# A change to a kernel

A Trainium2 kernel in raw Bass. Each change is traced through the code before it is run; then its result is given, and at the end why.

## The inputs

From the reference program:

~~~python
D_MODEL = 1024
BATCH = 1
SEQ = 256
DEPTH = 2
N_MIXERS = 3
PLE_DIM = 256
D_FF = 4 * D_MODEL
RMS_EPS = 1e-6
SC_WIDTH = 3
ATTN_HEAD_DIM = 128
ATTN_HEADS_PER_GROUP = D_MODEL // ATTN_HEAD_DIM
DILATED_PATTERNS = ((128, 1), (512, 4), (2048, 16))
N_ATTN_GROUPS = len(DILATED_PATTERNS)
ROPE_THETA = 500000.0
ROPE_DIM = ATTN_HEAD_DIM // 4
D_RNN = 1280
N_LRU_BLOCKS = 10
LRU_BLOCK = D_RNN // N_LRU_BLOCKS
LRU_CONV_WIDTH = 4
LRU_C = 8.0
N_LAYERS_A = len(range(0, DEPTH, N_MIXERS))
N_LAYERS_B = len(range(1, DEPTH, N_MIXERS))
N_LAYERS_C = len(range(2, DEPTH, N_MIXERS))
N_A_LAYERS = DEPTH // 2
N_B_LAYERS = DEPTH - N_A_LAYERS
D_FF_2 = 2816
S5_GROUP_CH = 16
S5_GROUPS = D_MODEL // S5_GROUP_CH
S5_STATE = 64
DT_MIN = 0.001
DT_MAX = 0.1
N_HEADS = 16
HEAD_DIM = D_MODEL // N_HEADS
N_KV_HEADS = 4
Q_PER_KV = N_HEADS // N_KV_HEADS
CMP_LEN = 32
CMP_STRIDE = 16
CMP_HIDDEN = 2 * HEAD_DIM
SEL_LEN = 64
SEL_TOPN = 8
WIN = 512
WIN_QB = 128
SEL_QB = 64
N_BRANCH = 3
def setup_inputs(seed=0):
    out = dict(first_inputs(seed))
    for name, value in second_inputs(seed + 1).items():
        if name != "x":
            out[name + "_2"] = value
    return out
def setup_inputs(seed=0):
    import zlib
    import numpy as np
    out = dict(_drawn_inputs(seed))
    spreads = {}
    factors = {'norm_ple': 6.722,
     'ffn1_norm_2': 4.868,
     'mix_norm_2': 6.149,
     'ffn2_norm_2': 5.469,
     's5_a_re_2': 64.0,
     's5_log_dt_2': 2.776,
     's5_b_re_2': 3.462,
     's5_b_im_2': 3.427,
     's5_c_re_2': 3.407,
     's5_c_im_2': 3.342,
     'kv_norm_2': 8.0,
     'k_norm_cmp_2': 34.627,
     'k_norm_slc_2': 8.0,
     'k_norm_win_2': 8.0,
     'cmp_pos_k_2': 8.0,
     'q_norm_2': 8.0,
     'cmp_pos_v_2': 8.0}
    for name, (base, spread) in spreads.items():
        noise = np.random.default_rng([zlib.crc32(name.encode()), seed]).standard_normal(out[name].shape)
        drawn = base * np.exp(spread * noise) if base else spread * noise
        out[name] = __import__('jax').numpy.asarray(drawn.astype(out[name].dtype))
    for name, factor in factors.items():
        out[name] = (out[name] * factor).astype(out[name].dtype)
    return out
~~~

## The kernel

This version passes the check below. Parts that the changes do not touch are left out, as marked.

~~~python
import math
from contextlib import ExitStack
import numpy as np
import concourse.bass as bass
from concourse import mybir
ALU = mybir.AluOpType
ACT = mybir.ActivationFunctionType
AX = mybir.AxisListType
F32 = mybir.dt.float32
F32R = mybir.dt.float32r
BF16 = mybir.dt.bfloat16
I32 = mybir.dt.int32
P = 128
SEQ = 256
D = 1024
KC = D // P
TT = SEQ // P
# ... lines 18 to 40 left out
SK = SEQ // SL
JJ = ST // KC
# ... lines 43 to 45 left out
NH, HD, KVH = 16, 64, 4
REP = NH // KVH
CL, CS = 32, 16
NCMP = (SEQ - CL) // CS + 1
NWIN = NCMP + 1
# ... lines 51 to 95 left out
SEM_NAMES = (
# ... lines 97 to 109 left out
    "u5_ready", "u2_dve", "u2_act", "u2_pool", "bu_done", "turned", "summed", "drive", "z_ready", "z_free",
    "x_half", "x_ready", "x_last", "y_done", "gelu_done", "y_turned", "y5_ready", "g_hi", "g_lo",
    "src_ready", "k_scaled", "k_sq", "k_sum", "k_mean", "k_root", "k_step", "k_ready", "vs_ready", "blk_ready",
# ... lines 113 to 119 stand in the diff
S5_ANGLE = 11
PIECES = 8
TABLE_AT = ((1, 4, 8, 12), (3, 7, 11, 14))
def program(nc, A):
    with ExitStack() as ctx:
        def sb(name, shape, dt=F32, scope=ctx):
            return scope.enter_context(nc.sbuf_tensor(name, shape, dt))
# ... lines 127 to 129 left out
        both = [None, None]
        sb("both_offset", [P, 48])
        both[1] = sb("both1", [P, KC, ROW], F32R)
# ... lines 133 to 211 left out
        with ExitStack() as s:
            table = [sb(f"table{i}", [P, TABLE], scope=s) for i in range(TSLOTS - 1)] + [table4]
            u5 = sb("u5", [P, KC, SEQ], scope=s)
# ... lines 215 to 224 stand in the diff
            with ExitStack() as t:
                w1 = sb("w1", [P, CL, 2 * HD], scope=t)
                blk = sb("blk", [P, CL, 2, NWIN], scope=t)
                w2 = sb("w2", [P, 2, HD], scope=t)
                hg = sb("hg", [P, 2, 2, NWIN], scope=t)
# ... lines 230 to 234 left out
            with ExitStack() as t:
                q2 = sb("q2", [P, NQ, SEQ], scope=t)
                wg = sb("wg", [P, KC, 3 * NH], scope=t)
                with ExitStack() as w:
                    wg_hi = sb("wg_hi", [P, KC, 3 * NH], F32R, scope=w)
# ... lines 240 to 248 stand in the diff
                nmx = sb("nmx", [P, 4, 2, 3], scope=t)
                qv = sb("qv", [P, 2, TT, NH], scope=t)
                qe = sb("qe", [P, TT], scope=t)
        w1v = tbl[:].rearrange("p n k -> p (n k)").rearrange("p (l d) -> p l d", l=CL)
        lg_of = [lg[:, 0], lg[:, 1],
                 src[:].rearrange("p k c t -> p (k c t)")[:, 0:2 * 3 * P].rearrange("p (r k) -> p r k", r=2),
                 lg3[:]]
        spare = ptn[:].rearrange("p b r k -> p (b r k)")
        gate_raw = wg[0:3 * NH].rearrange("p c n -> p (c n)")[:, 0:SEQ]
        def sum_bank(n):
            return DB[2] if n in (2, 3) else XB
# ... lines 260 to 277 left out
        def y_of(c, jj):
            rows = slice(SK * (c % 2), SK * (c % 2) + SK)
            return DB[c // 2][rows].rearrange("k (r j q) -> k r j q", r=SL, j=JJ)[:, :, jj]
        psum = ctx.enter_context(nc.psum_tensor("psum", [P, 8, 512], F32))
        DB = [psum[:, b] for b in range(4)]
        U = [psum[:, 4], psum[:, 5]]
        MB = psum[:, 6]
        XB = psum[:, 7]
# ... lines 286 to 291 stand in the diff
            return DB[3] if n in (R_SC, R_WO, R_FIN, R_GLU, R_NWO) else MB
        def squares_read(n):
            return PAIRS * n - (n > R_FIN)
        def parts_copied(n):
            return n + (n < R_FIN)
        def hid_of(x, i, n):
            if (n - 1 - i) % 2 == 0:
                return hid_hi[:], hid_lo[:]
            return x_hi[1 - x][:, 0:2], x_lo[1 - x][:, 0:2]
# ... lines 301 to 308 left out
        sem = {name: ctx.enter_context(nc.semaphore(name)) for name in SEM_NAMES}
# ... lines 310 to 312 left out
        def col(name, c=0, n=1):
            return vec[:, VCOL[name] + c:VCOL[name] + c + n]
        def cst(name, n):
            return con[:, CCOL[name]:CCOL[name] + n]
        ident = cst("ident", P)
# ... lines 318 to 325 left out
        def gain(r, c):
# ... lines 327 to 329 left out
        x_hi, x_lo = [t_[:, :, 0:SEQ] for t_ in both], [t_[:, :, SEQ:2 * SEQ] for t_ in both]
        A_BANK, B_BANK, THIRD, RES_BANK = U[0], MB, U[1], (U[0], DB[0])
# ... lines 332 to 384 left out
        def _(pe):
# ... lines 386 to 462 left out
            def down_unit(g0, k, hid_count, hid, first=False, tell=False, mid=None):
# ... lines 464 to 466 left out
                for m in range(KC):
                    for c in range(2):
                        cols = slice(c * D + m * P, c * D + (m + 1) * P)
# ... lines 470 to 500 left out
            def norm_bcast(n):
                pe.wait_ge(sem["diag_ready"], n + 1)
                nc.tensor.matmul(norm_bank(n)[:, SEQ:2 * SEQ], ones[:], diag[:].rearrange("p t q -> p (t q)"),
                                 start=True, stop=True, skip_group_check=True).then_inc(sem["bcast_ready"], 1)
            def residual_units(stage, x, arrive):
                for m in range(PAIRS):
# ... lines 507 to 510 left out
                    bank = DB[m % 2] if stage == "glu" else RES_BANK[m % 2]
# ... lines 512 to 560 left out
            def bias_tables():
                pe.wait_ge(sem["misc_landed"], 80)
                pe.wait_ge(sem["rel_ready"], 1)
                nc.tensor.matmul(DB[0][0:NH, 0:NDIST], rel[:], oh[:], start=True, stop=True,
                                 skip_group_check=True).then_inc(sem["bv_done"], 1)
            def ffn(f, n, normed=True, r=None, side=None):
# ... lines 567 to 583 left out
                for k in range(0, FFN_PAIRS - 1):
# ... lines 585 to 592 left out
                    if k == 0:
                        if side is not None:
                            side[3]()
                            pe.wait_ge(sem["vc_ready"], 1)
# ... lines 597 to 605 left out
            def ple(l, n):
# ... lines 607 to 611 left out
                for m in range(PAIRS):
                    if m:
                        pe.wait_ge(sem["h_ready"], hbase(n) + m)
                    for q in range(2):
                        for c in range(2):
                            cols = slice(c * D + (2 * m + q) * P, c * D + (2 * m + q + 1) * P)
# ... lines 618 to 631 left out
            def fin_sums(m):
                pe.wait_ge(sem["fin_ready"], 1)
                pe.wait_ge(sem["sq_ready"], PAIRS * R_FIN + m + 1)
                if m == 0:
                    nc.tensor.matmul(DB[3][:, 0:2 * TT], zero[:, 0:P], zero[:, 0:2 * TT], start=True, stop=False,
                                     skip_group_check=True)
# ... lines 638 to 643 left out
            def fin_bcast():
# ... lines 645 to 647 left out
                nc.tensor.matmul(DB[3][:, 0:SEQ], ones[:], ssum[:, 0],
                                 start=True, stop=True, skip_group_check=True).then_inc(sem["bcast_ready"], 1)
# ... lines 650 to 704 left out
            def scores_of(i, side):
# ... lines 706 to 713 left out
                for gr in range(NG):
                    bank = DB[1 + gr // 2][:, (gr % 2) * SEQ:(gr % 2 + 1) * SEQ]
# ... lines 716 to 740 left out
            def qkv_units(k, i, first):
                for u in range(9):
                    bank = U3[u % 3]
# ... lines 744 to 750 left out
                    if u < 6:
                        up_unit(g + u, k, XBUF[n], bank, (sem["xl_ready"], XBASE[n], 1) if first and u == 0 else None,
# ... lines 753 to 763 left out
            def out_unit(m):
# ... lines 765 to 768 left out
                for c, j in ([(c, j) for c in range(2) for j in range(KC)] if done_after else
# ... lines 770 to 775 left out
                    cols = slice(c * D + j * P, c * D + (j + 1) * P)
# ... lines 777 to 845 left out
            def head_sum(count, width):
                pe.wait_ge(sem["k_sq"], count)
                nc.tensor.matmul(sum_bank(count)[:, 0:width], cst("half", P), norm_buffers(count, width)[1],
                                 start=True, stop=True, skip_group_check=True).then_inc(sem["k_sum"], 1)
            def compress(kind):
# ... lines 851 to 854 left out
                for l in range(CL):
                    for half in range(2):
                        rows = slice(half * HD, (half + 1) * HD)
                        part = slice(l % CT * 2 * NWIN, (l % CT + 1) * 2 * NWIN)
                        last = nc.tensor.matmul(DB[half][part, 0:P],
                                                blk[rows, l, :, :].rearrange("p c n -> p (c n)"),
                                                [w1, w1v][kind][rows, l, :],
                                                start=l < CT, stop=l >= CL - CT, skip_group_check=True)
                        if l == CL - 1:
                            last.then_inc(sem["hid_done"], 1)
            def turn_hidden(kind):
                pe.wait_ge(sem["hid_copied"], kind + 1)
                for half in range(2):
                    last = nc.tensor.matmul(DB[0][:, half * 2 * NWIN:(half + 1) * 2 * NWIN], hraw[:, half, :],
                                            cst("ident4", 2 * NWIN), start=True, stop=True, skip_group_check=True)
                last.then_inc(sem["hid_turned"], 1)
            def keys_out():
                pe.wait_ge(sem["hg_ready"], 1)
                for half in range(2):
                    rows = slice(half * HD, (half + 1) * HD)
                    last = nc.tensor.matmul(DB[3][rows, 0:2 * NCMP], w2[:, 0, :], hg[:, half, :, 0:NCMP],
                                            start=True, stop=True, skip_group_check=True)
                last.then_inc(sem["w2_done"], 1)
# ... lines 878 to 888 stand in the diff
            pe.wait_ge(sem["src_ready"], 1)
            up_unit(g + 2, 0, x, U[0])
            pe.wait_ge(sem["src_ready"], 2)
            token_unit(g + 3, 0, x, U[1])
# ... lines 893 to 895 left out
            up_unit(g + 4, 0, x, U[0])
            pe.wait_ge(sem["vs_ready"], 1)
            token_unit(g + 5, 0, x, U[1])
# ... lines 899 to 915 left out
            def gate_turn():
                pe.wait_ge(sem["gate_act"], 1)
                for t in range(TT):
                    last = nc.tensor.transpose(DB[0][:, SEQ + t * 64:SEQ + t * 64 + 3 * NH],
                                               gate_raw[:, t * P:(t + 1) * P], ident[0:3 * NH, 0:3 * NH])
                last.then_inc(sem["gate_pe"], 1)
            up_unit(g, 0, x, q_bank[0], (sem["xl_ready"], XBASE[n], 1), None, gate_chunk, squares=(n, 0))
            def q_sums(u):
# ... lines 924 to 927 left out
                for c in range(2):
                    for t in range(TT):
                        last = nc.tensor.matmul(q_total(u)[:, t, 2 * c:2 * c + 2], squares[:, c, t],
                                                cst("half", P)[:, 0:P:HD], start=True, stop=True, skip_group_check=True)
                last.then_inc(sem["k_sum"], 1)
            def n_scores(hd):
                if hd:
                    pe.wait_ge(sem["n_log"], hd)
# ... lines 936 to 962 stand in the diff
                out = [[XB, MB][ch % 2][b * HD:(b + 1) * HD, 0:SEQ] for b in range(2)]
                dims = [slice((2 * (ch // 4) + b) * HD, (2 * (ch // 4) + b + 1) * HD) for b in range(2)]
# ... lines 965 to 973 stand in the diff
                                         skip_group_check=True)
                    for b in range(2):
                        last = nc.tensor.matmul(out[b][:, P:SEQ], vs[:, br, 1, dims[b]], ptn[:, b, br, SEQ:SEQ + P],
                                                start=False, stop=br == 1, skip_group_check=True)
                        if br == 1:
                            last.then_inc(sem["n_pv"], 1)
            g, g_q = BASE["nwo"], BASE["qg"]
            OUT_AT = (9, 11, 13, 15, 16, 17)
            def out_part(ch):
                pe.wait_ge(sem["lo_ready"], g + 2)
                pe.wait_ge(sem["n_lo"], ch + 1)
                for m in range(2):
                    for q in range(2):
                        last = exact(DB[2 + m][:, q * SEQ:(q + 1) * SEQ], wide(slot(g + m), ch, q),
                                     (x_hi[0][:, ch], x_lo[0][:, ch]), ch == 0 and q == 0, ch == KC - 1)
                    if ch == KC - 1:
                        last.then_inc(sem["unit_done"], 1)
            def third_part(c):
# ... lines 992 to 994 left out
                pe.wait_ge(sem["n_lo"], c + 1)
# ... lines 996 to 1035 left out
        def _(act):
            copy = lambda out, in_, **kw: nc.scalar.activation(out, in_, ACT.Copy, **kw)
            def done(g0, k=0):
                act.wait_ge(sem["unit_done"], g0 + 1 + RING * k)
            def split(g0, k=0):
# ... lines 1041 to 1045 left out
                copy(w_hi[:, g % RING], raw[:, g % RING]).then_inc(sem["hi_ready"], 1)
# ... lines 1047 to 1073 left out
            def norm_part(n):
                act.wait_ge(sem["sq_used"], squares_read(n) + PAIRS)
                copy(ssum[:, 0], norm_bank(n)[:, 0:SEQ]).then_inc(sem["part_copied"], 1)
            def norm(n):
                act.wait_ge(sem["bcast_ready"], n + 1)
                copy(rs[:, 0], norm_bank(n)[:, SEQ:2 * SEQ]).then_inc(sem["rs_ready"], 1)
                if n == R_FIN:
                    copy(ssum[:, 1], norm_bank(n)[:, 0:SEQ]).then_inc(sem["fin_scale"], 1)
# ... lines 1082 to 1086 left out
            def mlp(l, r):
# ... lines 1088 to 1091 left out
                def high(i):
# ... lines 1093 to 1095 left out
                    copy(hid_of(XM[l], i, MLP_PAIRS)[0], tb[:]).then_inc(sem["hid_hi_ready"], 1)
# ... lines 1097 to 1100 left out
                copy(p_hi[:], p_in[:]).then_inc(sem["p_hi_ready"], 1)
# ... lines 1102 to 1125 left out
            def bias_copy():
                act.wait_ge(sem["bv_done"], 1)
                copy(bv[:], DB[0][0:NH, 0:NDIST]).then_inc(sem["bv_copied"], 1)
                act.dma_start(posc[:], A["cmp_pos"]).then_inc(sem["cmpw_landed"], 16)
                act.dma_start(w2[:], A["cmp_w2"]).then_inc(sem["cmpw_landed"], 16)
# ... lines 1131 to 1137 left out
            def ffn(f, r, n, x=True, side=None):
# ... lines 1139 to 1142 left out
                def high(i):
# ... lines 1144 to 1146 left out
                    copy(hid_of(XF[f], i, FFN_PAIRS)[0], tc[:]).then_inc(sem["hid_hi_ready"], 1)
# ... lines 1148 to 1199 left out
            act_fn = nc.scalar.activation
            act.wait_ge(sem["vec_landed"], 16)
            act_fn(sm[:, 0], col("ldt", 0, ST), ACT.Exp).then_inc(sem["sm_act"], 1)
# ... lines 1203 to 1209 left out
            copy(w_hi[:, 0, half:], raw[:, 0, half:]).then_inc(sem["hi_ready"], 1)
# ... lines 1211 to 1213 left out
            for g in range(1, RING):
                act.wait_ge(raw_landed[g], 16)
                copy(w_hi[:, g], raw[:, g]).then_inc(sem["hi_ready"], 1)
                for m in range(2 * g - 2, 2 * g):
                    squares(R_IN, m)
            def unit_circle():
                act.wait_ge(sem["sm_dve"], S5_ANGLE)
                act_fn(sm[:, 8], sm[:, 5], ACT.Abs).then_inc(sem["sm_act"], 1)
                act_fn(e_one[:, :, 1], sm[:, 5], ACT.Sin).then_inc(sem["sm_act"], 1)
                act.wait_ge(sem["sm_act"], 3)
                act.wait_ge(sem["fill_done"], 4)
                act_fn(e_one[:, :, 0], sm[:, 8], ACT.Sin, scale=-1.0, bias=halfpi[:]).then_inc(sem["sm_act"], 1)
            def conv_triple(g0, k, j, first=False):
                done(g0, k)
                copy(tb[:], two(U[0])).then_inc(sem["c_copied"], 1)
# ... lines 1229 to 1239 left out
                for q in range(2):
                    act_fn(yc[:, q], vp[:, q, 2:SEQ + 2], ACT.Copy,
                           scale=col("conv", 2 * KC + q + 2 * j)).then_inc(sem["tap_done"], 1)
# ... lines 1243 to 1245 left out
                copy(x_hi[1][:, bass.ds(2 * j, 2), :], tc[:]).then_inc(sem["y_hi"], 1)
# ... lines 1247 to 1257 left out
            act_fn(ang[:, 0], ang[:, 1], ACT.Abs).then_inc(sem["sin_ready"], 1)
            act_fn(rope_s[:], ang[:, 1], ACT.Sin).then_inc(sem["sin_ready"], 1)
            act.wait_ge(sem["sin_ready"], 2)
            act_fn(rope_c[:], ang[:, 0], ACT.Sin, scale=-1.0, bias=halfpi[:]).then_inc(sem["sin_ready"], 1)
# ... lines 1262 to 1271 left out
            def pt_copy(hd, side, b):
# ... lines 1273 to 1275 left out
                copy(pt[:, b], TBK[(NG * side + b) % 2][:, 0:NG * P]).then_inc(sem["pt_copied"], 1)
# ... lines 1277 to 1287 left out
            def value_copy(g0, k, i, gr):
# ... lines 1289 to 1291 left out
                bank = U3[(6 + gr) % 3]
# ... lines 1293 to 1347 left out
            def move(half):
                act.wait_ge(sem["u5_ready"], 4 * half + 4)
                own = [(1, 2), (1, 3)] + [(2, q) for q in range(JJ)]
# ... lines 1351 to 1354 left out
            def gelu(b):
# ... lines 1356 to 1358 left out
                act_fn(g5, DB[b], ACT.Gelu_apprx_tanh).then_inc(sem["gelu_done"], 1)
            def high(b):
# ... lines 1361 to 1364 left out
                copy(x_hi[1][:, 2 * b:2 * b + 2], y5[:, 2 * b:2 * b + 2]).then_inc(sem["g_hi"], 1)
# ... lines 1366 to 1378 left out
            for m in range(PAIRS):
                done(BASE["glu"] + m)
                act_fn(tb[:], two(DB[m % 2]), ACT.Sigmoid).then_inc(sem["gate_ready"], 1)
# ... lines 1382 to 1389 left out
            def key_norm_act(count, width, part):
                flat = norm_buffers(count, width)
                if part == 0:
                    act.wait_ge(sem["k_scaled"], count)
                    act_fn(flat[1], flat[0], ACT.Square).then_inc(sem["k_sq"], 1)
                else:
                    act.wait_ge(sem["k_mean"], count)
                    act_fn(flat[1], flat[2], ACT.Ln).then_inc(sem["k_root"], 1)
                    act.wait_ge(sem["k_root"], 2 * count - 1)
                    act_fn(flat[1], flat[1], ACT.Exp, scale=-0.5).then_inc(sem["k_root"], 1)
# ... lines 1400 to 1418 left out
            def copy_hidden(kind):
                act.wait_ge(sem["hid_done"], 2 * (kind + 1))
                for half in range(2):
                    last = copy(hraw[:, half], DB[half][:, 0:P])
                last.then_inc(sem["hid_copied"], 1)
            def gelu_hidden(kind):
                act.wait_ge(sem["hid_turned"], kind + 1)
                if kind:
                    act.wait_ge(sem["w2_done"], 1)
                act_fn(hg[:].rearrange("p e a n -> p (e a n)"), DB[0][:, 0:4 * NWIN],
# ... lines 1429 to 1435 stand in the diff
                copy(wg_hi[:], wg[:]).then_inc(sem["wg_hi_ready"], 1)
            copy_hidden(0)
            side = {0: lambda: gelu_hidden(0),
                    1: lambda: (copy_hidden(1), key_norm_act(3, 2 * NCMP, 0)),
                    2: lambda: gelu_hidden(1),
                    3: lambda: (copy_values(), key_norm_act(3, 2 * NCMP, 1)),
# ... lines 1442 to 1444 left out
            def q_copy(u):
                done(g + u)
                act_fn(q2[:, 2 * u:2 * u + 2].rearrange("p c t -> p (c t)"), q_bank[u], ACT.Copy,
                       scale=col("qn")).then_inc(sem["k_sq"], 1)
                if u >= 2:
                    act.wait_ge(sem["k_sum"], 3 + u - 1)
                act_fn(q_squares[u % 2][:].rearrange("p c t -> p (c t)"), q_bank[u],
# ... lines 1452 to 1454 left out
            copy(gate_raw, DB[0][0:3 * NH, 0:SEQ]).then_inc(sem["gate_act"], 1)
# ... lines 1456 to 1459 left out
            for t in range(TT):
                last = act_fn(gate[:, t], DB[0][:, SEQ + t * 64:SEQ + t * 64 + 3 * NH], ACT.Sigmoid,
                              scale=rs_tok[:, t:t + 1])
            last.then_inc(sem["gate_act"], 1)
            def n_copy(hd):
                b = hd % 2
# ... lines 1466 to 1480 stand in the diff
                           accum_out=dn[:, b, 1 + br, 0:1])
# ... lines 1482 to 1490 stand in the diff
            q_copy(2)
            split(g + 2)
            n_exp(1)
            q_copy(3)
            for step in range(2, NH + 3):
                if step >= 3:
# ... lines 1497 to 1504 stand in the diff
            s, half = g % RING, UNIT // 2
            done(g)
            act.wait_ge(raw_landed[s], 16 * ((g + RING) // RING + 1))
            copy(w_hi[:, s, 0:half], raw[:, s, 0:half]).then_inc(sem["half_hi"], 1)
            copy(w_hi[:, s, half:], raw[:, s, half:]).then_inc(sem["hi_ready"], 1)
# ... lines 1510 to 1520 left out
        def _(pool):
# ... lines 1522 to 1547 left out
            def input_matrices():
# ... lines 1549 to 1579 left out
                for g2 in range(2):
                    rows, at = slice(g2 * S5_STATE, (g2 + 1) * S5_STATE), slice(g2 * S5_CH, (g2 + 1) * S5_CH)
                    pool.tensor_copy(cb[rows, 0, :, at], c5[rows, 0])
                    link(pool.tensor_scalar(cb[rows, 1, :, at], c5[rows, 1], -1.0, None, ALU.mult))
                for ri, (x0, x1, op) in enumerate(((0, 1, ALU.subtract), (1, 0, ALU.add))):
                    tt(t_a, s5b[:, x0], z_re, ALU.mult)
                    link(tt(t_b, s5b[:, x1], z_im, ALU.mult))
                    for g2 in range(2):
                        rows, at = slice(g2 * S5_STATE, (g2 + 1) * S5_STATE), slice(g2 * S5_CH, (g2 + 1) * S5_CH)
# ... lines 1589 to 1665 left out
            tt(fin_w[:, :, 1], col("final", 0, KC), col("final", 0, KC), ALU.mult).then_inc(sem["fin_ready"], 1)
# ... lines 1667 to 1700 left out
            for c in range(KC - 1):
# ... lines 1702 to 1707 left out
                tt(x, z, e[:, 0].unsqueeze(1).broadcast_to([P, 2, JJ, SK]), ALU.mult).then_inc(sem["x_half"], 1)
# ... lines 1709 to 1719 left out
            def query_factors(u):
                pool.wait_ge(sem["q_var"], u + 2)
                cols = slice(4 * u, 4 * u + 4)
                tt(qv[:, 1, :, cols], qv[:, 0, :, cols], nhalf[:, 0:TT].unsqueeze(2).broadcast_to([P, TT, 4]),
# ... lines 1724 to 1726 left out
            for hd in range(NH):
                if 1 <= hd <= 2:
# ... lines 1729 to 1739 stand in the diff
            tt, stt, ts = dve.tensor_tensor, dve.scalar_tensor_tensor, dve.tensor_scalar
            rs_b = rs[:, 0].unsqueeze(1).broadcast_to([P, 2, SEQ])
            def done(g0, k=0):
# ... lines 1743 to 1757 left out
            def add(m, part, scale=1.0):
                pair = h[:, 2 * m:2 * m + 2]
                stt(pair, part, scale, pair, ALU.mult, ALU.add).then_inc(sem["h_ready"], 1)
            def fin_norm():
# ... lines 1762 to 1764 left out
                ts(fin_m2[:], sums[:, 1], 1.0 / D, None, ALU.mult).then_inc(sem["fin_mean"], 1)
                dve.wait_ge(sem["fin_mean"], 1)
                stt(fin_var[:, 1], fin_var[:, 0], EPS, fin_m2[:], ALU.mult, ALU.add).then_inc(sem["var_ready"], 1)
# ... lines 1768 to 1770 left out
                tt(ssum[:, 0].rearrange("p (t q) -> p t q", t=TT), eye,
                   fin_rs[:, 0].unsqueeze(2).broadcast_to([P, TT, P]), ALU.mult).then_inc(sem["diag_ready"], 1)
            def norm(n):
# ... lines 1774 to 1777 left out
                ts(var_tok[:], norm_bank(n)[:, 0:TT], 1.0 / D, EPS, ALU.mult, ALU.add).then_inc(sem["var_ready"], 1)
# ... lines 1779 to 1781 left out
                tt(diag[:], ident.unsqueeze(1).broadcast_to([P, TT, P]),
                   rs_tok[:].unsqueeze(2).broadcast_to([P, TT, P]), ALU.mult).then_inc(sem["diag_ready"], 1)
# ... lines 1784 to 1810 left out
            def table_inner(c):
# ... lines 1812 to 1816 left out
                dve.tensor_copy(kk[:, 32:P], U[1][:, 32:P]).then_inc(sem["tab_kk"], 1)
# ... lines 1818 to 1823 left out
            def mlp(l, n, r, late):
                g, first, hb = BASE[f"mlp{l}"], MLP_PAIRS * l, HID_BASE[f"mlp{l}"]
                def relu(i):
                    done(g + up_at(i))
                    stt(ta[:], two(mlp_bank(i)), 0.0, rs_b, ALU.max, ALU.mult).then_inc(sem["relu_ready"], 1)
# ... lines 1829 to 1857 left out
            def ffn(f, n, r, x=True, late=None, side=None):
# ... lines 1859 to 1881 left out
                else:
                    dve.wait_ge(sem["k_ready"], 2)
# ... lines 1884 to 1922 left out
            def step(ins, n):
# ... lines 1924 to 2005 left out
            first_split(0, slice(UNIT // 2, UNIT)).then_inc(sem["lo_ready"], 1)
# ... lines 2007 to 2023 left out
            def conv_triple(g0, k, j, first=False):
# ... lines 2025 to 2030 left out
                tt(v, tb[:], two(U[1]), ALU.mult).then_inc(sem["v_raw"], 1)
# ... lines 2032 to 2041 left out
                for tap in range(1, 3):
                    dve.wait_ge(sem["tap_done"], 6 * j + 2 * tap)
                    for q in range(2):
                        w = vec[:, bass.ds(VCOL["conv"] + (2 - tap) * KC + q + 2 * j, 1)]
                        x_ = vp[:, q, 2 - tap:SEQ + 2 - tap]
                        stt(yc[:, q], x_, w, yc[:, q], ALU.mult, ALU.add).then_inc(sem["tap_done"], 1)
                done(g0 + 2, k)
                tt(tc[:], two(XB), rs_b, ALU.mult).then_inc(sem["b_scaled"], 1)
# ... lines 2050 to 2068 left out
            stt(sin_rs[:], rope_s[:], cst("sgn", 1), rs[:, 0], ALU.mult, ALU.mult).then_inc(sem["rope_rs"], 1)
# ... lines 2070 to 2072 left out
            def softmax_in(hd):
# ... lines 2074 to 2080 left out
                for t, part in enumerate((lg0, lg1)):
                    dve.tensor_reduce(nmax[:, t:t + 1], part[:], AX.XY, ALU.max,
                                      negate=True).then_inc(sem["max_done"], 1)
                dve.wait_ge(sem["max_done"], 2 * (hd + 1))
                ts(nbias[:], nmax[:], SCALE, None, ALU.mult).then_inc(sem["bias_ready"], 1)
# ... lines 2086 to 2094 left out
            def rope(g0, k, i, u, first):
# ... lines 2096 to 2098 left out
                bank = two(U3[u % 3])
# ... lines 2100 to 2103 left out
                dve.stream_shuffle(swap[:], bank[0:32], half_swap).then_inc(sem["swapped"], 1)
# ... lines 2105 to 2153 left out
            def gelu_low(b):
                dve.wait_ge(sem["g_hi"], b + 1)
                cs = slice(2 * b, 2 * b + 2)
                tt(x_lo[1][:, cs], y5[:, cs], x_hi[1][:, cs].bitcast(F32), ALU.subtract).then_inc(sem["g_lo"], 1)
            m1, m2 = [ta, sq[:, 0]], [tb, sq[:, 1]]
            def turn(c):
# ... lines 2160 to 2165 left out
                tt(m1[c % 2][:], s_, e[:, 0:1].broadcast_to([P, 2, SEQ]), ALU.mult).then_inc(sem["turned"], 1)
# ... lines 2167 to 2212 left out
            def blocks(kind):
# ... lines 2214 to 2219 left out
                for a in range(2):
                    whole = src[:, kind, a, :]
                    windows = bass.AP(whole.tensor, whole.offset, [list(whole.ap[0]), [CS, NCMP], [1, CL]])
                    last = tt(blk[:, :, a, 0:NCMP].rearrange("p l n -> p n l"), windows,
                              posc[:, kind].unsqueeze(1).broadcast_to([P, NCMP, CL]), ALU.add)
# ... lines 2225 to 2227 left out
            def key_mean(n, width):
                dve.wait_ge(sem["k_sum"], n)
                ts(norm_buffers(n, width)[2], sum_bank(n)[:, 0:width], 1.0 / HD, EPS, ALU.mult, ALU.add).then_inc(sem["k_mean"], 1)
            def key_norm(n, width, gain, out):
                a, y, m_, t_ = norm_buffers(n, width)
                dve.wait_ge(sem["k_root"], 2 * n)
                tt(t_, y, y, ALU.mult).then_inc(sem["k_step"], 1)
                dve.wait_ge(sem["k_step"], 3 * n - 2)
                stt(t_, t_, -0.5, m_, ALU.mult, ALU.mult).then_inc(sem["k_step"], 1)
# ... lines 2237 to 2243 stand in the diff
            for kind in range(2):
                split(g + kind)
            done(g + 2)
            tt(ta[:], two(U[0]), rs_b, ALU.mult).then_inc(sem["k_scaled"], 1)
            blocks(0)
            for m in range(PAIRS):
                x_low("kv", m)
# ... lines 2251 to 2264 stand in the diff
                dve.tensor_copy(norm_buffers(3, 2 * NCMP)[0], DB[3][:, 0:2 * NCMP]).then_inc(sem["k_scaled"], 1)
            def gate_weights_low():
                dve.wait_ge(sem["wg_hi_ready"], 1)
# ... lines 2268 to 2274 stand in the diff
            norm(R_FFN2)
            split(BASE["ffn2"] + 3 * FFN_PAIRS - 1)
            ts(qe[:], var_tok[:], EPS / NSCALE ** 2, None, ALU.mult).then_inc(sem["q_var"], 1)
            def query_sums(u):
                dve.wait_ge(sem["q_var"], 1)
                dve.wait_ge(sem["k_sum"], 3 + u + 1)
                for t in range(TT):
                    last = ts(qv[:, 0, t, 4 * u:4 * u + 4], q_total(u)[:, t], 1.0 / (HD * NSCALE ** 2), qe[:, t:t + 1],
                              ALU.mult, ALU.add)
                last.then_inc(sem["q_var"], 1)
            def compressed_bias():
# ... lines 2286 to 2291 stand in the diff
                    .then_inc(sem["cb_ready"], 1)
            split(g)
            dve.wait_ge(sem["gate_act"], 2)
            for t in range(TT):
                last = ts(gate[:, t, 0:NH], gate[:, t, 0:NH],
# ... lines 2297 to 2299 left out
            def logits(hd):
                b = hd % 4
                dve.wait_ge(sem["n_s"], hd + 1)
                if hd >= 4:
                    dve.wait_ge(sem["n_t"], hd - 3)
                near, far = tbl[:, hd, P:2 * P], tbl[:, hd, :]
# ... lines 2306 to 2320 stand in the diff
                tt(nm[:, b, 1:3, 1], nmx[:, b, :, 1], nmx[:, b, :, 2], ALU.min).then_inc(sem["n_max"], 1)
            def scale(hd):
                b = hd % 4
                dve.wait_ge(sem["n_exp"], hd + 1)
                dve.reciprocal(fac[:, b].rearrange("p r t -> p (r t)"),
                               dn[:, b].rearrange("p r t -> p (r t)")).then_inc(sem["n_rec"], 1)
# ... lines 2327 to 2337 stand in the diff
            query_sums(0)
            dve.wait_ge(sem["cb_ready"], 2)
            logits(0)
# ... lines 2341 to 2346 left out
            for step in range(2, NH + 2):
                if step < NH:
                    logits(step)
                if step <= NH:
                    scale(step - 1)
                if step == 2:
# ... lines 2353 to 2431 left out
def _constants():
# ... lines 2433 to 2437 left out
    near, far = [], []
# ... lines 2439 to 2447 left out
    half = ROPE // 2
# ... lines 2449 to 2514 left out
~~~

## The check

Each version is built for the chip and then run in the instruction-level simulator with its race detector on. The run must end, and the outputs must be finite and agree with the reference within bounds. A version can fail by a data race, a semaphore race, a deadlock, NaN or inf, wrong values, a read of memory that it has not written, or a refusal by the build. The simulator fills memory that was never written with NaN and refuses most reads of bytes that still belong to an earlier tile.

## Change 1, to the kernel above

~~~diff
--- before.py
+++ after.py
@@ -113,7 +113,7 @@
     "hid_done", "hid_copied", "hid_turned", "hg_ready", "w2_done", "vc_ready", "bv_done", "bv_copied", "cb_ready",
     "rel_ready", "q_var", "q_fac",
     "wg_hi_ready", "wg_lo_ready", "gate_pe", "gate_act", "n_s", "n_log",
-    "n_top", "n_max", "n_exp", "n_rec", "n_fac", "n_near", "n_far", "n_t", "n_ta", "n_pv", "n_hi", "n_lo",
+    "n_top", "n_max", "n_exp", "n_rec", "n_fac", "n_scaled", "n_t", "n_ta", "n_pv", "n_hi", "n_lo",
 )
 TAIL = ((2,), (3, 4), (5, 6), ())
 S5_R = 31
@@ -215,10 +215,9 @@
         y5 = u5
         with ExitStack() as s:
             src = sb("src", [P, 2, 2, SEQ], scope=s)
-            ks = sb("ks", [P, 2, 2, SEQ], scope=s)
+            ks = [sb("ks0", [P, 2, NCMP + SEQ], scope=s), sb("ks1", [P, 2, SEQ], scope=s)]
             vs = sb("vs", [P, 2, TT, KVH * HD], scope=s)
-            kcmp = sb("kcmp", [P, 2, NCMP], scope=s)
-            vcmp = sb("vcmp", [NCMP, KVH, HD], scope=s)
+            vcmp = sb("vcmp", [32 + NCMP, KVH, HD], scope=s)
             cmp_bias = sb("cmp_bias", [P, TT * NCMP, NH], scope=s)
             tbl = sb("tbl", [P, NH, SEQ], scope=s)
             gate = sb("gate", [P, TT, 3 * NH], scope=s)
@@ -240,9 +239,9 @@
                     wg_lo = sb("wg_lo", [P, KC, 3 * NH], F32R, scope=w)
                 lg3 = sb("lg3", [P, 2, 3 * P], scope=t)
                 lg = sb("lg", [P, 2, 2, 3 * P], scope=t)
-                lgc = sb("lgc", [P, 4, TT, NCMP], scope=t)
+                lgc = sb("lgc", [P, 4, TT, 32], scope=t)
                 ptn = sb("ptn", [P, 2, 2, 3 * P], scope=t)
-                ptc = sb("ptc", [NCMP, 2, SEQ], scope=t)
+                ptc = sb("ptc", [32 + NCMP, 2, P], scope=t)
                 nm = sb("nm", [P, 4, 3, TT], scope=t)
                 dn = sb("dn", [P, 4, 3, TT], scope=t)
                 fac = sb("fac", [P, 4, 3, TT], scope=t)
@@ -286,6 +285,10 @@
         U3 = [U[0], U[1], XB]
         q_bank = [U[0], U[1], XB, MB]
         q_squares = [ta, tb]
+        Q1 = NCMP + P
+        NEAR, FAR = slice(NCMP, Q1), slice(Q1 + NCMP, Q1 + NCMP + SEQ)
+        def cmp_scores(t):
+            return DB[0][:, t * Q1:t * Q1 + NCMP]
         def q_total(u):
             return DB[2 + u % 2][:, 0:TT * 4].rearrange("p (t n) -> p t n", t=TT)
         def norm_bank(n):
@@ -878,11 +881,12 @@
             def values_out():
                 pe.wait_ge(sem["hg_ready"], 2)
                 pe.wait_ge(sem["k_scaled"], 3)
-                for kh in range(KVH):
-                    a, half = kh // 2, kh % 2
-                    last = nc.tensor.matmul(DB[3][0:NCMP, 256 + kh * HD:256 + (kh + 1) * HD],
-                                            hg[:, half, a, 0:NCMP], w2[:, 1, :],
-                                            start=True, stop=True, skip_group_check=True)
+                for t in range(TT):
+                    for kh in range(KVH):
+                        a, half = kh // 2, kh % 2
+                        last = nc.tensor.matmul(DB[3][32 * t:32 * t + NCMP, 256 + kh * HD:256 + (kh + 1) * HD],
+                                                hg[:, half, a, 0:NCMP], w2[:, 1, :],
+                                                start=True, stop=True, skip_group_check=True)
                 last.then_inc(sem["w2_done"], 1)
             up_unit(g, 0, x, U[0], (sem["xl_ready"], XBASE[n], 1), squares=(n, 0))
             up_unit(g + 1, 0, x, U[1], head=lambda: norm_sum(n), mid=lambda: norm_bcast(n))
@@ -936,27 +940,25 @@
                 pe.wait_ge(sem["k_sq"], 3 + 2 * (hd // 4) + 2)
                 b, a, rows = hd % 2, hd // 8, slice((hd % 2) * HD, (hd % 2 + 1) * HD)
                 q = q2[rows, hd // 2]
-                for br in range(2):
-                    bank = DB[br]
-                    nc.tensor.matmul(bank[:, 0:P], q[:, 0:P], ks[rows, br, a, 0:P], start=True, stop=True,
-                                     skip_group_check=True)
-                    nc.tensor.matmul(bank[:, P:P + SEQ], q[:, P:SEQ], ks[rows, br, a, :], start=True, stop=True,
-                                     skip_group_check=True)
-                for t in range(TT):
-                    last = nc.tensor.matmul(DB[0][:, 3 * P + t * NCMP:3 * P + (t + 1) * NCMP],
-                                            q[:, t * P:(t + 1) * P], kcmp[rows, a, :], start=True, stop=True,
-                                            skip_group_check=True)
+                nc.tensor.matmul(DB[0][:, 0:Q1], q[:, 0:P], ks[0][rows, a, 0:Q1], start=True, stop=True,
+                                 skip_group_check=True)
+                nc.tensor.matmul(DB[0][:, Q1:FAR.stop], q[:, P:SEQ], ks[0][rows, a, :], start=True, stop=True,
+                                 skip_group_check=True)
+                nc.tensor.matmul(DB[1][:, NEAR], q[:, 0:P], ks[1][rows, a, 0:P], start=True, stop=True,
+                                 skip_group_check=True)
+                last = nc.tensor.matmul(DB[1][:, FAR], q[:, P:SEQ], ks[1][rows, a, :], start=True, stop=True,
+                                        skip_group_check=True)
                 last.then_inc(sem["n_s"], 1)
             def n_turn(hd):
                 b = hd % 4
                 if hd:
                     pe.wait_ge(sem["n_ta"], hd)
-                pe.wait_ge(sem["n_near"], hd + 1)
-                pe.wait_ge(sem["n_far"], hd + 1)
+                pe.wait_ge(sem["n_scaled"], hd + 1)
+                nc.tensor.transpose(U[0][0:64, 3 * P:4 * P], lgc[:, b].rearrange("p t n -> p (t n)"), ident)
                 for br in range(2):
                     for j in range(3):
-                        nc.tensor.transpose(U[br][:, j * P:(j + 1) * P], lg_of[b][:, br, j * P:(j + 1) * P], ident)
-                    last = nc.tensor.transpose(U[br][0:NCMP, 3 * P:4 * P], lgc[:, b, br, :], ident)
+                        last = nc.tensor.transpose(U[br][:, j * P:(j + 1) * P], lg_of[b][:, br, j * P:(j + 1) * P],
+                                                   ident)
                 last.then_inc(sem["n_t"], 1)
             def n_values(ch):
                 heads = (2 * ch, 2 * ch + 1)
@@ -965,9 +967,11 @@
                 if ch >= 2:
                     pe.wait_ge(sem["n_lo"], ch - 1)
                 pe.wait_ge(sem["n_ta"], heads[1] + 1)
-                for b in range(2):
-                    nc.tensor.matmul(out[b], vcmp[:, 2 * (ch // 4) + b, :], ptc[:, b, :], start=True, stop=False,
-                                     skip_group_check=True)
+                for t in range(TT):
+                    own = slice(32 * t, 32 * t + NCMP)
+                    for b in range(2):
+                        nc.tensor.matmul(out[b][:, t * P:(t + 1) * P], vcmp[own, 2 * (ch // 4) + b, :], ptc[own, b, :],
+                                         start=t == 0, stop=False, skip_group_check=True)
                 for br in range(2):
                     for b in range(2):
                         nc.tensor.matmul(out[b], vs[:, br, 0, dims[b]], ptn[:, b, br, 0:SEQ], start=False, stop=False,
@@ -1429,7 +1433,10 @@
                        ACT.Gelu_apprx_tanh).then_inc(sem["hg_ready"], 1)
             def copy_values():
                 act.wait_ge(sem["w2_done"], 2)
-                copy(vcmp[:].rearrange("c k d -> c (k d)"), DB[3][0:NCMP, 256:512]).then_inc(sem["vc_ready"], 1)
+                for t in range(TT):
+                    own = slice(32 * t, 32 * t + NCMP)
+                    last = copy(vcmp[own].rearrange("c k d -> c (k d)"), DB[3][own, 256:512])
+                last.then_inc(sem["vc_ready"], 1)
                 act.dma_start(wg[:], A["gate_w"]).then_inc(sem["wg_landed"], 16)
             def gate_weights_high():
                 act.wait_ge(sem["wg_landed"], 16)
@@ -1466,15 +1473,15 @@
                 act.wait_ge(sem["n_t"], hd + 1)
                 if hd >= 2:
                     act.wait_ge(sem["n_pv"], 2 * (hd // 2))
+                copy(ptc[:, b], U[0][0:32 + NCMP, 3 * P:4 * P])
                 for br in range(2):
-                    copy(ptn[:, b, br], U[br][:, 0:3 * P])
-                    last = copy(ptc[:, b, br * P:(br + 1) * P], U[br][0:NCMP, 3 * P:4 * P])
+                    last = copy(ptn[:, b, br], U[br][:, 0:3 * P])
                 last.then_inc(sem["n_ta"], 1)
             def n_exp(hd):
                 b = hd % 4
                 act.wait_ge(sem["n_max"], hd + 1)
                 for t in range(TT):
-                    act_fn(lgc[:, b, t], lgc[:, b, t], ACT.Exp, bias=nm[:, b, 0, t:t + 1],
+                    act_fn(lgc[:, b, t, 0:NCMP], lgc[:, b, t, 0:NCMP], ACT.Exp, bias=nm[:, b, 0, t:t + 1],
                            accum_out=dn[:, b, 0, t:t + 1])
                 for br in range(2):
                     act_fn(lg_of[b][:, br, 0:P], lg_of[b][:, br, 0:P], ACT.Exp, bias=nmx[:, b, br, 0:1],
@@ -1482,9 +1489,6 @@
                     last = act_fn(lg_of[b][:, br, P:3 * P], lg_of[b][:, br, P:3 * P], ACT.Exp,
                                   bias=nm[:, b, 1 + br, 1:2], accum_out=dn[:, b, 1 + br, 1:2])
                 last.then_inc(sem["n_exp"], 1)
-            def n_high(ch):
-                act.wait_ge(sem["n_pv"], 2 * ch + 2)
-                copy(x_hi[0][:, ch], [XB, MB][ch % 2][:, 0:SEQ]).then_inc(sem["n_hi"], 1)
             q_copy(1)
             split(g + 1)
             n_exp(0)
@@ -1497,8 +1501,6 @@
                     n_copy(step - 3)
                 if step < NH:
                     n_exp(step)
-                if step >= 4 and step % 2 == 0:
-                    n_high((step - 4) // 2)
                 if step == 3:
                     split(g + 3)
             g = BASE["nwo"]
@@ -1729,11 +1731,13 @@
                     query_factors(1 + hd)
                 b = hd % 4
                 pool.wait_ge(sem["n_fac"], hd + 1)
-                for t in range(TT):
-                    pool.tensor_scalar(lgc[:, b, t], lgc[:, b, t], fac[:, b, 0, t:t + 1], None, ALU.mult)
-                pool.tensor_scalar(lg_of[b][:, 1, 0:P], lg_of[b][:, 1, 0:P], fac[:, b, 2, 0:1], None, ALU.mult)
-                pool.tensor_scalar(lg_of[b][:, 1, P:3 * P], lg_of[b][:, 1, P:3 * P], fac[:, b, 2, 1:2], None,
-                                   ALU.mult).then_inc(sem["n_far"], 1)
+                own = lgc[:, b, :, 0:NCMP]
+                tt(own, own, fac[:, b, 0, :].unsqueeze(2).broadcast_to([P, TT, NCMP]), ALU.mult)
+                for t, cols in enumerate((slice(0, P), slice(P, 3 * P))):
+                    both_ = lg_of[b][:, :, cols]
+                    last = tt(both_, both_, fac[:, b, 1:3, t:t + 1].broadcast_to([P, 2, cols.stop - cols.start]),
+                              ALU.mult)
+                last.then_inc(sem["n_scaled"], 1)
             norm(R_NWO)
         @block.vector
         def _(dve):
@@ -2237,7 +2241,8 @@
                 dve.wait_ge(sem["k_step"], 3 * n - 1)
                 stt(y, t_, 1.5, y, ALU.add, ALU.mult).then_inc(sem["k_step"], 1)
                 dve.wait_ge(sem["k_step"], 3 * n)
-                stt(out, a, col(gain), y, ALU.mult, ALU.mult).then_inc(sem["k_ready"], 1)
+                stt(out, a.rearrange("p (c k) -> p c k", c=2), col(gain), y.rearrange("p (c k) -> p c k", c=2),
+                    ALU.mult, ALU.mult).then_inc(sem["k_ready"], 1)
             for kind in range(2):
                 done(g + kind)
                 tt(src[:, kind], two(U[kind]), rs_b, ALU.mult).then_inc(sem["src_ready"], 1)
@@ -2251,14 +2256,14 @@
             split(g + 2)
             split(g + 3)
             key_mean(1, 512)
-            key_norm(1, 512, "ksn", ks[:, 0].rearrange("p c t -> p (c t)"))
+            key_norm(1, 512, "ksn", ks[0][:, :, NCMP:])
             done(g + 4)
             dve.wait_ge(sem["k_ready"], 1)
             tt(ta[:], two(U[0]), rs_b, ALU.mult).then_inc(sem["k_scaled"], 1)
             split(g + 4)
             split(g + 5)
             key_mean(2, 512)
-            key_norm(2, 512, "kwn", ks[:, 1].rearrange("p c t -> p (c t)"))
+            key_norm(2, 512, "kwn", ks[1][:])
             blocks(1)
             def keys_in():
                 dve.wait_ge(sem["w2_done"], 1)
@@ -2268,7 +2273,7 @@
                 tt(wg_lo[:], wg[:], wg_hi[:].bitcast(F32), ALU.subtract).then_inc(sem["wg_lo_ready"], 1)
             side = {1: keys_in,
                     2: lambda: key_mean(3, 2 * NCMP),
-                    3: lambda: key_norm(3, 2 * NCMP, "kcn", kcmp[:].rearrange("p c n -> p (c n)")),
+                    3: lambda: key_norm(3, 2 * NCMP, "kcn", ks[0][:, :, 0:NCMP]),
                     4: gate_weights_low}
             ffn(2, None, R_FFN2, side=side)
             g = BASE["qg"]
@@ -2286,6 +2291,7 @@
                 dve.wait_ge(sem["tbl_landed"], 16 * P)
                 ends = slice(CL - 1, SEQ, CS)
                 seen = len(range(P)[ends])
+                dve.memset(lgc[:, :, :, NCMP:], 0.0)
                 dve.memset(cmp_bias[:, seen:NCMP], NEG)
                 dve.tensor_copy(cmp_bias[:, 0:seen], tbl[:, :, P + CL - 1:SEQ:CS].rearrange("p n c -> p c n"))
                 dve.tensor_copy(cmp_bias[:, NCMP:], tbl[:, :, ends].rearrange("p n c -> p c n"))\
@@ -2306,15 +2312,15 @@
                 dve.wait_ge(sem["q_fac"], 1 + hd // 4)
                 of = [qv[:, 1, t, hd:hd + 1] for t in range(TT)]
                 for t in range(TT):
-                    stt(lgc[:, b, t], DB[0][:, 3 * P + t * NCMP:3 * P + (t + 1) * NCMP], of[t],
+                    stt(lgc[:, b, t, 0:NCMP], cmp_scores(t), of[t],
                         cmp_bias[:, t * NCMP:(t + 1) * NCMP, hd], ALU.mult, ALU.add)
                 banks = psum[:, 0:2]
-                stt(lg_of[b][:, :, 0:P], banks[:, :, 0:P], of[0], near.unsqueeze(1).broadcast_to([P, 2, P]),
+                stt(lg_of[b][:, :, 0:P], banks[:, :, NEAR], of[0], near.unsqueeze(1).broadcast_to([P, 2, P]),
                     ALU.mult, ALU.add)
-                stt(lg_of[b][:, :, P:3 * P], banks[:, :, P:3 * P], of[1], far.unsqueeze(1).broadcast_to([P, 2, SEQ]),
+                stt(lg_of[b][:, :, P:3 * P], banks[:, :, FAR], of[1], far.unsqueeze(1).broadcast_to([P, 2, SEQ]),
                     ALU.mult, ALU.add).then_inc(sem["n_log"], 1)
                 dve.wait_ge(sem["n_log"], hd + 1)
-                dve.tensor_reduce(nm[:, b, 0, :], lgc[:, b], AX.X, ALU.max, negate=True)
+                dve.tensor_reduce(nm[:, b, 0, :], lgc[:, b, :, 0:NCMP], AX.X, ALU.max, negate=True)
                 dve.tensor_reduce(nmx[:, b], lg_of[b].rearrange("p r (j k) -> p r j k", j=3), AX.X, ALU.max,
                                   negate=True).then_inc(sem["n_top"], 1)
                 dve.wait_ge(sem["n_top"], hd + 1)
@@ -2327,11 +2333,9 @@
                 dve.wait_ge(sem["n_rec"], hd + 1)
                 tt(fac[:, b], fac[:, b], gate[:].rearrange("p t (r n) -> p r t n", n=NH)[:, :, :, hd],
                    ALU.mult).then_inc(sem["n_fac"], 1)
-                dve.wait_ge(sem["n_fac"], hd + 1)
-                ts(lg_of[b][:, 0, 0:P], lg_of[b][:, 0, 0:P], fac[:, b, 1, 0:1], None, ALU.mult)
-                ts(lg_of[b][:, 0, P:3 * P], lg_of[b][:, 0, P:3 * P], fac[:, b, 1, 1:2], None,
-                   ALU.mult).then_inc(sem["n_near"], 1)
             def n_low(ch):
+                dve.wait_ge(sem["n_pv"], 2 * ch + 2)
+                dve.tensor_copy(x_hi[0][:, ch], [XB, MB][ch % 2][:, 0:SEQ]).then_inc(sem["n_hi"], 1)
                 dve.wait_ge(sem["n_hi"], ch + 1)
                 tt(x_lo[0][:, ch], [XB, MB][ch % 2][:, 0:SEQ], x_hi[0][:, ch].bitcast(F32),
                    ALU.subtract).then_inc(sem["n_lo"], 1)
~~~

### Trace

1. Hunks in order.
 - Semaphores: `n_near` and `n_far` go, `n_scaled` comes.
 - `ks` becomes `ks0` [P,2,271] and `ks1` [P,2,256]; `kcmp` goes; `vcmp` has 47 rows.
 - `lgc` is [P,4,2,32]; `ptc` is [47,2,128].
 - `Q1`, `NEAR`, `FAR` and `cmp_scores` are new.
 - `values_out` writes DB[3] at partitions 0 and 32.
 - `n_scores` issues four matmuls.
 - `n_turn` waits `n_scaled` and makes one 64-row transpose.
 - `n_values` splits the compressed product by t.
 - `copy_values`, `n_copy` and `n_exp` follow the new shapes; `n_high` leaves ScalarE.
 - Pool scales all three branches.
 - `key_norm` splits its operands in two, with outputs in `ks`.
 - `compressed_bias` zeroes the `lgc` pads.
 - `logits` uses the new slices.
 - DVE's scaling goes, and `n_low` makes the high copy.

2. Score columns. NCMP = (256-32)//16+1 = 15 and Q1 = 143. NEAR is 15:143 and FAR is 158:414. The first matmul fills DB[0] 0:143 from 15 compressed keys and 128 selected keys. The second fills 143:414, which is 271 columns, the whole `ks[0]` row. `cmp_scores(1)` is 143:158. DB[1] is written at 15:143 and 158:414 only, and `banks[:, :, NEAR]` and `FAR` read exactly those. Is a hole read? No: 143:158 of DB[1] is read by nothing printed. Everything stays under 512 columns.

3. Key writers. `key_norm(1)` writes `ks[0][:, :, NCMP:]` [P,2,256], `key_norm(2)` writes `ks[1]`, and `key_norm(3)` writes `ks[0][:, :, 0:NCMP]` [P,2,15]. Inputs of width 512 and 30 split as c=2. `keys_out` lays its columns out as (a n), 15 each, so the split matches. The `kcmp` bytes have moved under the same `k_ready` increments. The first waits ahead of `n_scores(0)` are partly left out, but a later `key_norm` adds no new ordering need.

4. Space. `ks` grows by 120 bytes and `kcmp` gave up 120; `lgc` grows by 544 and `ptc` shrinks by 1024. The sum falls.

5. The early `lgc` memset: could it strike bytes still in use? If NQ = 8, q2 is 8192 bytes and wg 1536; `lg3` takes 3072 bytes, the size of `wg_hi` plus `wg_lo`, and `lg` 6144, so `lgc` starts near 18944 of the scope. That overlaps the former `blk` (16384:20480), not the gate weights. `blk` is last read by `compress(1)`. DVE has since gone through the third key norm, the FFN and `norm(R_FFN2)`, which follow those matmuls on the PE queue. The place where `compressed_bias` is called is left out; it is defined after `ffn(2, ...)`. The pads are written before `cb_ready` and then `n_fac`, both from DVE, and Pool's `n_scaled` carries that to the transpose. In-place exp and scaling touch only 0:15, so the pads remain zero.

6. Pool scaling. `tt(own, own, fac[:, b, 0, :]...)` broadcasts [P,2] to [P,2,15]. `fac[:, b, 1:3, t:t+1]` is [P,2,1], broadcast to 128 and then 256 columns; r = 1 and 2 match br = 0 and 1. All operands are SBUF, so Pool may take them. `n_scaled` rises once per head, at the last instruction; each Q7 core takes its instructions in order and completion joins all eight cores. Reuse of `fac` and `lg_of` for hd+4 stands behind `pe`'s `n_t`, via `dve.wait_ge(sem["n_t"], hd - 3)`. For hd=4 that is n_t ≥ 1, which follows n_scaled ≥ 1. Neither removed semaphore has a printed waiter left.

7. Transpose and copies. `lgc[:, b]` is [128,64]; its transpose goes to U[0][0:64, 384:512]. Query tile 0 lands in rows 0:15 and tile 1 in rows 32:47. `copy(ptc[:, b], U[0][0:47, ...])` reads only written rows. `n_ta` sits on the last `ptn` copy, and ScalarE is FIFO. For hd=2 the wait is n_pv ≥ 2, and for hd=15 it is 14, so PE has finished with that `ptc` slot.

8. `values_out`. K is 128, outputs start at partitions 0 and 32, and the columns are disjoint. Each `start=True` clears bits, not data, and nothing accumulates afterwards. These are column tiles of one row span, in different quadrants. `copy_values` copies rows 0:15 and 32:47 after `w2_done` 2. `vcmp` rows 15:32 are never written; are they read? `own` skips them.

9. `n_low`. It waits n_pv ≥ 2ch+2, copies to `x_hi`, increments `n_hi`, waits, then subtracts and increments `n_lo`. DVE used to wait for ScalarE's `n_hi`, which itself waited on the same `n_pv`; the dependency only shortens, so no new cycle arises. PE's bank reuse and `out_part` wait on `n_lo`, which now covers both reads.

10. `n_values`, written bits. For ch=0 the bank is XB. t=0, b=0 has `start=True` on rows 0:64, columns 0:128; b=1 has it on rows 64:128. Does t=1 with `start=False` add to stale columns 128:256? The Trainium skill's PSUM page gives the zero region as the whole 2 KiB bank on the written quadrants, so those bits are clear and t=1 overwrites. The `vs` matmuls then add, br=1 likewise. The sums are right.

11. `n_values`, row position. `own` for t=0 is partitions 0:15 and for t=1 is 32:47, on both `vcmp` and `ptc`. Stationary and moving operands start together at 32, which is legal. But t=0 then sits in row tile 0 and t=1 in row tile 32. The order is (t0,b0), (t0,b1), (t1,b0), (t1,b1), all into one bank; (t0,b0) and (t1,b0) share quadrants 0 and 1, (t0,b1) and (t1,b1) quadrants 2 and 3. No wait stands between them. Is queue order enough? The TensorE page says matmuls in distinct row groups run concurrently, starting about 4 ns apart. The PSUM page says different row tiles may not access one bank at the same time, that software must synchronise them, and that two such writes into one bank × quadrant raise the collision at four or more columns. Here there are 128. Disjoint columns do not help.

12. Is that hazard older? The replaced loop had one row position, 0:15, for both b. `compress` uses rows 0:64 and 64:128 but sends them to `DB[half]`, separate banks. Successive `n_scores` heads change row halves in DB[0] and DB[1], with `n_log` between. So the printed earlier code keeps row tiles apart, and this pair is new, for all eight chunks.

13. Weighing. Shapes, counts, pads and accumulation close. The one open fault is step 11: two row tiles writing one bank × quadrant with nothing ordering them, met first at `n_values(0)`. It occurs in every run if the detector follows row tiles; if the simulator treats TensorE as strictly serial, the values come out right. The forecast is a PSUM bank conflict, with real doubt on that point.

Verdict before the run: it fails with a data race (chance of passing: 45 in 100).

### Result

The version failed with a data race.

~~~text
PsumBankConflict: PSUM bank conflict (core 0): PE WRITE(psum) and the earlier PE WRITE(psum) both use PSUM bank 7, partitions 0-31, and nothing orders them: the earlier instruction is PE instruction #12605 and engine PE is only synchronized with PE instructions through #12600. PSUM collision: two Tensor Engine matmuls from different row tiles (stationary operands at SBUF partitions 0 and 32, tiling mode 32x64) write the same PSUM bank quadrant (partitions 0-63 and 0-63) without ordering. The PE array runs different row tiles of one tiling mode concurrently; on trn2 this is NRT error 1004 (PSUM_COLLISION) at 4 or more fp32 columns per matmul and silently wrong sums at 1-2 columns.
Prior Instruction I-14161 :  PE Matmult wait:S[n_ta]>=2 out=[dt.float32@psum_set+3584:[[4096, 64], [1, 128]]] in=[dt.float32@ptc_set:[[256, 15], [1, 128]], dt.float32@vcmp_set:[[256, 15], [1, 64]]] start_tensor_calc=True stop_tensor_calc=False tile_size=(32, 64) tile_position=(0, 0) 
Current Instruction I-14163 :  PE Matmult out=[dt.float32@psum_set+3712:[[4096, 64], [1, 128]]] in=[dt.float32@ptc_set+8192:[[256, 15], [1, 128]], dt.float32@vcmp_set+8192:[[256, 15], [1, 64]]] start_tensor_calc=False stop_tensor_calc=False tile_size=(32, 64) tile_position=(32, 0) 
~~~

## Trying a fix

Step 11 found it: `n_values(0)` writes bank 7, `XB`, from SBUF partitions 0 (I-14161) and 32 (I-14163), and PE is synchronized only through #12600. The repair can order both t=0 products before t=1; a counted wait there keeps the split layout.

~~~diff
--- before.py
+++ after.py
@@ -114,5 +114,5 @@
     "rel_ready", "q_var", "q_fac",
     "wg_hi_ready", "wg_lo_ready", "gate_pe", "gate_act", "n_s", "n_log",
-    "n_top", "n_max", "n_exp", "n_rec", "n_fac", "n_scaled", "n_t", "n_ta", "n_pv", "n_hi", "n_lo",
+    "n_top", "n_max", "n_exp", "n_rec", "n_fac", "n_scaled", "n_t", "n_ta", "n_row0", "n_pv", "n_hi", "n_lo",
 )
 TAIL = ((2,), (3, 4), (5, 6), ())
@@ -970,7 +970,11 @@
                 for t in range(TT):
                     own = slice(32 * t, 32 * t + NCMP)
+                    if t:
+                        pe.wait_ge(sem["n_row0"], ch + 1)
                     for b in range(2):
-                        nc.tensor.matmul(out[b][:, t * P:(t + 1) * P], vcmp[own, 2 * (ch // 4) + b, :], ptc[own, b, :],
-                                         start=t == 0, stop=False, skip_group_check=True)
+                        last = nc.tensor.matmul(out[b][:, t * P:(t + 1) * P], vcmp[own, 2 * (ch // 4) + b, :],
+                                                ptc[own, b, :], start=t == 0, stop=False, skip_group_check=True)
+                    if t == 0:
+                        last.then_inc(sem["n_row0"], 1)
                 for br in range(2):
                     for b in range(2):
~~~

The b=1 product of t=0 raises `n_row0` once per chunk, and matmuls complete in order, so a wait for ch + 1 covers both t=0 writes before row tile 32 starts. The increment precedes its wait, so no deadlock arises. The semaphore total returns to the count before the change. The later `vs` products use all 128 rows, another tiling mode, as they already followed the compressed product. The main remaining risk is a fault past `n_values(0)` that the stop hid. Chance of passing: 85 in 100.

The patched version passed the check.

The run confirms that waiting for `n_row0` removes the conflict and that no further fault stood behind it in the simulator; the patched version was not run on a chip. The patch cures the fault: the increment sits on the last t=0 matmul, so it fires on completion. It gives up any overlap between the two row tiles, once per chunk, and keeps every part of the change.

## Why change 1 failed

The rule comes from the message and from the Trainium skill's PSUM page, which agree: different row tiles may not write one bank and quadrant at the same time, and disjoint columns do not separate them. In the kernel that passed first, one matmul per head covered all queries, with `vcmp` and `ptc` both starting at partition 0, so one row tile did all the compressed products. A chip would be harmed: the page measured error 1004 at four or more columns, and here there are 128.

The trace in hindsight. Step 11 decided it, with the row positions, the shared quadrants and the missing wait, and step 13 placed the first conflict at `n_values(0)`. The first result settles step 13's doubt whether the detector follows row tiles inside the PE queue: it does. The pass of the patched version agrees with step 13 that this was the one open fault for the check. Step 5 rested on a guessed `NQ = 8` and on the left-out call of `compressed_bias`; step 3 rested partly on left-out waits. Neither carried the verdict.

To carry over. When a matmul is split so that its operands start at different 32-partition offsets, check whether the pieces write the same PSUM bank and quadrant in one tiling mode with no wait between them, since disjoint columns and queue order do not protect different row tiles of one tiling mode.
